# A change to a kernel

A Trainium2 kernel in raw Bass. Each change is traced through the code before it is run; then its result is given, and at the end why.

## The inputs

From the reference program:

~~~python
D_MODEL = 1024
BATCH = 1
SEQ = 256
DEPTH = 2
DEC_BATCH = 1
DEC_SEQ = 1024
PAST_LEN = 256
GRID_W = 64
N_EVEN = (DEPTH + 1) // 2
N_ODD = DEPTH // 2
A_WIDTH = D_MODEL // 2
A_GROUPS = 4
A_GROUP_DIM = A_WIDTH // A_GROUPS
CHUNK = 128
B_HEADS = 4
B_DK = (D_MODEL // 2) // B_HEADS
B_DV = (D_MODEL // 2) // B_HEADS
RET_CHUNK = 128
ROPE_BASE = 10000.0
ROPE_PAIRS_AXIS = B_DK // 4
POOL_WINDOWS = (2, 4, 8, 16)
POOL_GROUPS = len(POOL_WINDOWS)
POOL_DIM = D_MODEL // POOL_GROUPS
D_FF = 4 * D_MODEL
EPS = 1e-6
QK_W = B_HEADS * B_DK
V_W = B_HEADS * B_DV
IN_SPLITS = (A_WIDTH, 2 * A_WIDTH, 2 * A_WIDTH + QK_W, 2 * A_WIDTH + 2 * QK_W,
             2 * A_WIDTH + 2 * QK_W + V_W, 2 * A_WIDTH + 2 * QK_W + 2 * V_W)
IN_WIDTH = 2 * A_WIDTH + 2 * QK_W + 3 * V_W
OUT_WIDTH = A_WIDTH + V_W
kernel_name = "hybrid_gmlp_retention_pool_diffusion_step"
_drawn_inputs = setup_inputs
def setup_inputs(seed: int = 0) -> dict:
    key = jax.random.key(seed)
    ks = jax.random.split(key, 24)
    f32 = jnp.float32
    nrm = lambda k, shape, s: jax.random.normal(k, shape, f32) * s
    gammas = 1.0 - 2.0 ** (-5.0 - jnp.arange(B_HEADS, dtype=f32))
    decay_base = jnp.log(-jnp.log(gammas))
    return {
        "x_prompt": nrm(ks[0], (BATCH, SEQ, D_MODEL), 1.0),
        "x_sample": nrm(ks[1], (DEC_BATCH, DEC_SEQ, D_MODEL), 1.0),
        "state_ret": nrm(ks[2], (DEC_BATCH, N_EVEN, 2, B_HEADS, B_DK, B_DV), 0.5),
        "c": nrm(ks[3], (DEC_BATCH, D_MODEL), 1.0),
        "c_ctx": nrm(ks[4], (D_MODEL,), 1.0),
        "ada_w": nrm(ks[5], (DEPTH, D_MODEL, 6 * D_MODEL), 0.5 * D_MODEL ** -0.5),
        "ada_b": nrm(ks[6], (DEPTH, 6 * D_MODEL), 0.01),
        "norm_mix": 1.0 + nrm(ks[7], (DEPTH, D_MODEL), 0.05),
        "norm_mlp": 1.0 + nrm(ks[8], (DEPTH, D_MODEL), 0.05),
        "mlp_w1": nrm(ks[9], (DEPTH, D_MODEL, D_FF), D_MODEL ** -0.5),
        "mlp_w2": nrm(ks[10], (DEPTH, D_FF, D_MODEL), D_FF ** -0.5),
        "ev_w_in": nrm(ks[11], (N_EVEN, D_MODEL, IN_WIDTH), D_MODEL ** -0.5),
        "ev_w_s": nrm(ks[12], (N_EVEN, A_GROUPS, CHUNK, CHUNK), CHUNK ** -0.5),
        "ev_b_s": 1.0 + nrm(ks[13], (N_EVEN, A_GROUPS, CHUNK), 0.1),
        "ev_vnorm": 1.0 + nrm(ks[14], (N_EVEN, A_GROUPS, A_GROUP_DIM), 0.05),
        "ev_decay": decay_base[None, None, :] + nrm(ks[15], (N_EVEN, 2, B_HEADS), 0.1),
        "ev_w_out": nrm(ks[16], (N_EVEN, OUT_WIDTH, D_MODEL), OUT_WIDTH ** -0.5),
        "od_w_pool": nrm(ks[17], (N_ODD, POOL_GROUPS, POOL_DIM, POOL_DIM), POOL_DIM ** -0.5),
        "od_pool_scale": 1.0 + nrm(ks[18], (N_ODD, D_MODEL), 0.1),
        "final_norm": 1.0 + nrm(ks[19], (D_MODEL,), 0.05),
    }
def setup_inputs(seed=0):
    import zlib
    import numpy as np
    out = dict(_drawn_inputs(seed))
    spreads = {}
    factors = {'ev_b_s': 3.946,
     'ev_vnorm': 7.988,
     'state_ret': 2.749,
     'norm_mlp': 2.959,
     'od_pool_scale': 3.259}
    for name, (base, spread) in spreads.items():
        noise = np.random.default_rng([zlib.crc32(name.encode()), seed]).standard_normal(out[name].shape)
        drawn = base * np.exp(spread * noise) if base else spread * noise
        out[name] = __import__('jax').numpy.asarray(drawn.astype(out[name].dtype))
    for name, factor in factors.items():
        out[name] = (out[name] * factor).astype(out[name].dtype)
    return out
~~~

## The kernel

This version passes the check below. Parts that the changes do not touch are left out, as marked.

~~~python
import numpy as np
import concourse.bass as bass
from concourse import mybir
F32 = mybir.dt.float32
F32R = mybir.dt.float32r
ALU = mybir.AluOpType
ACT = mybir.ActivationFunctionType
P = 128
D = 1024
DT = D // P
SAMPLE, PROMPT = 1024, 256
T = SAMPLE + PROMPT
# ... lines 13 to 19 left out
HT = UC // P
# ... lines 21 to 25 left out
TB = [(0, 512, 1), (512, 512, 1), (1024, 256, 0)]
NTB = len(TB)
# ... lines 28 to 68 left out
END_BLOCKS = (2, 0, 1)
BY_END = [(t, d) for t in END_BLOCKS for d in range(DT)]
BY_OUT = BY_PAIR[:PAIRS * (N_OUT - 1)] + [(t, DT - HT + f) for t in END_BLOCKS for f in range(HT)]
FIRST_TILE = [0, 2, 6, NT]
UNITS = [(nth, g) for nth in range(NTB) for g in range(DT // HT)]
BY_UNIT = [(END_BLOCKS[nth], HT * g + f) for nth, g in UNITS for f in range(HT)]
# ... lines 75 to 118 left out
PLAIN_BLOCKS = (END_BLOCKS, (1, 0, 2))
# ... lines 120 to 166 left out
def after(eng, sem, n):
    if isinstance(n, int) and n <= 0:
        return
    eng.wait_ge(sem, n)
def build(nc, ctx, x_prompt, x_sample, state_ret, c, c_ctx, ada_w, ada_b, norm_mix, norm_mlp, mlp_w1, mlp_w2,
# ... lines 172 to 238 left out
    pH = at("pH", A_M, [P, 2, HT, 512], F32R)
    pL = at("pL", A_M + 8, [P, 2, HT, 512], F32R)
    pF = at("pF", A_M + 16, [P, HT, 512])
# ... lines 242 to 261 left out
    gain = [small(f"gain{q}", [P, DT, 2]) for q in range(4)]
# ... lines 263 to 274 left out
    zt = small("zt", [P, DT, 2])
# ... lines 276 to 314 left out
    S = [[at("SF0", A_AD, [P, HEADS, P]), at("SF1", A_AD + 2, [P, HEADS, P])],
         [at("SB0", A_M + 18, [P, HEADS, P]), at("SB1", A_V + 8, [P, HEADS, P])]]
# ... lines 317 to 319 left out
    bank = [pair[i // 2][:, 512 * (i % 2):512 * (i % 2 + 1)] for i in range(8)]
# ... lines 321 to 343 left out
    xt_mm, xt_ev, x_spilled, ada0_mm, mod_ok, gain_ok = (sem("xt_mm"), sem("xt_ev"), sem("x_spilled"), sem("ada0_mm"),
                                                         sem("mod_ok"), sem("gain_ok"))
# ... lines 346 to 365 left out
    c_mm, p_full, p_hi, p_lo = sem("c_mm"), sem("p_full"), sem("p_hi"), sem("p_lo")
    pool_mm, pool_ev = sem("pool_mm"), sem("pool_ev")
# ... lines 368 to 404 left out
    def ada_turned(tiles, cond):
        if 2 * tiles * P <= 512:
            return ADA_BANK[:, cond * tiles * P:(cond + 1) * tiles * P]
        return (ADA_BANK, ADA_SECOND)[cond][:, 0:tiles * P]
    TURN = {0: 0, 1: 1, 3: 2}
    def shift(q, d, cond):
        return mod[:, q // 2, 3 * DT * (q % 2) + d, cond:cond + 1]
# ... lines 412 to 436 left out
    def chunk_bank(cond):
        return (ADA_BANK, ROW_BANK)[cond][:, 0:ADA_BATCH * P]
# ... lines 439 to 471 left out
    def _(sp):
# ... lines 473 to 609 left out
        def mlp(l):
# ... lines 611 to 699 left out
            def second_loads(s, plain=False):
# ... lines 701 to 708 left out
                for p, name in (("pb", "p"), ("6", "T2"), ("5", "T1"), ("7", "T3"), ("3", "B22"), ("4", "T4")):
                    if plain and name in ("T2", "T3", "T4"):
                        continue
# ... lines 712 to 730 left out
    def _(act):
# ... lines 732 to 742 left out
        def rms(tb):
            n0, n1 = TB[tb][0] // P, (TB[tb][0] + TB[tb][1]) // P
            act.wait_ge(sq_ok, n1)
            nc.scalar.activation(ysum[:, n0:n1, 1], ysum[:, n0:n1, 0], ACT.Sqrt, bias=eps_t[:, :], scale=1.0 / D).then_inc(rms_ok, 1)
# ... lines 747 to 756 left out
        def apply_hi(tb, ds=range(DT)):
            for d in ds:
# ... lines 759 to 762 left out
                nc.scalar.activation(hH[:, d, cols(tb)], hs_b[i % 2][:, 0:TB[tb][1]], ACT.Identity,
                                     bias=shift(0, d, TB[tb][2])).then_inc(h_hi, 1)
# ... lines 765 to 779 left out
        def decay_tables():
# ... lines 781 to 784 left out
            nc.scalar.activation(ned[:, :], dec[:, :], ACT.Copy, scale=-1.0).then_inc(dec_tab, 1)
            act.wait_ge(dec_tab, 2)
            nc.scalar.activation(kd[:, 0:4], ned[:, 0:4], ACT.Exp, scale=csm[:, P:P + 1]).then_inc(dec_tab, 1)
            nc.scalar.activation(kd[:, 4:8], ned[:, 4:8], ACT.Exp, scale=csm[:, P + 1:P + 2]).then_inc(dec_tab, 1)
            nc.scalar.activation(cd[:, :], ned[:, :], ACT.Exp, scale=float(P)).then_inc(dec_tab, 1)
# ... lines 790 to 824 left out
        for ui, (kind, half, _, tok) in enumerate(IN_UNITS):
            for g in range(IN_GROUPS[ui]):
# ... lines 827 to 835 left out
                if ui == 10 and g == 7:
                    act.wait_ge(pos_in, 16)
                    for a in range(4):
                        for h in range(HEADS):
                            e = nc.scalar.activation(tab[:, a, h, :], tab[:, a, h, :], ACT.Exp,
                                                     scale=ned[:, 4 * (a % 2) + h:4 * (a % 2) + h + 1])
# ... lines 842 to 862 left out
                else:
# ... lines 864 to 872 left out
                    else:
# ... lines 874 to 876 left out
                        ev = nc.scalar.activation(qk[:, hd, cols(tb)], src, ACT.Copy,
                                                  scale=float(P) ** -0.5 if kind == "k" else 1.0)
# ... lines 879 to 882 left out
                if ui == 2 and g == 1:
                    act.wait_ge(v_stat, NT)
                    nc.scalar.activation(vmv[:, :, 1], vmv[:, :, 1], ACT.Sqrt, bias=eps_t[:, :]).then_inc(v_sd, 1)
# ... lines 886 to 899 left out
        for k in range(NT + 3):
# ... lines 901 to 905 left out
            n = k - 1
            if 0 <= n < NT:
                act.wait_ge(y_stat, n + 1)
                nc.scalar.activation(rmv[n % 2][:, :, 1], rmv[n % 2][:, :, 1], ACT.Sqrt, bias=eps_t[:, :]).then_inc(y_sd, 1)
            if 0 <= n < NT:
                act.wait_ge(y_nmr, n + 1)
                after(act, bt_mm, n - 1)
                for d in range(2):
                    for h in range(HEADS):
                        j = HEADS * d + h
                        ev = nc.scalar.activation(yn[n % 2][:, d, h, :], bank[2 + 2 * (n % 2) + d][:, h * P:(h + 1) * P],
                                                  ACT.Identity, scale=rmv[n % 2][:, j, 1:2], bias=rnm[n % 2][:, j:j + 1])
                    ev.then_inc(yn_ok, 1)
        act.wait_ge(bt_mm, NT)
        split_static(U_OUT + 1)
        for u in range(N_OUT - 1):
            split_static(U_OUT + 2 + u)
        def tile_square(q, j):
            c, src, dst = STAT[q], tile_pair(q, j)[:, :], (sq_tok if q == 1 else sq_norm)[:, :]
            if q == 2:
                src, dst = tile_rows(END_TILES[j], src), tile_at[END_TILES[j]][0]
            act.wait_ge(n_mm, NT * NTH[q] + j + 1)
            after(act, n_sq, NT * NTH[q] + j)
            nc.scalar.activation(dst, src, ACT.Square, accum_out=ysum[:, j, c:c + 1]).then_inc(n_sq, 1)
        def tile_sd(q, nth):
            c, j0, j1 = STAT[q], FIRST_TILE[nth], FIRST_TILE[nth + 1]
            act.wait_ge(n_sq, NT * NTH[q] + j1)
            nc.scalar.activation(ysum[:, j0:j1, c + 1], ysum[:, j0:j1, c], ACT.Sqrt, bias=eps_t[:, :], scale=1.0 / D).then_inc(n_sd, 1)
        def norm_hi(q, nth, d):
            tb, i = END_BLOCKS[nth], DT * nth + d
            act.wait_ge(n_xg, GRP * MLP_NTH[q] + i + 1)
            nc.scalar.activation(h_part(q, 0, d, tb), XG[q][i % 2][:, 0:TB[tb][1]], ACT.Identity,
                                 bias=shift(q, d, TB[tb][2])).then_inc(h_hi, 1)
        def pool_sd(j):
            c = STAT[2]
            act.wait_ge(n_sq, NT + j + 1)
            nc.scalar.activation(ysum[:, j, c + 1:c + 2], ysum[:, j, c:c + 1], ACT.Sqrt, bias=eps_t[:, :], scale=1.0 / D).then_inc(t_sd, 1)
        def pool_tile_hi(j):
            c = STAT[2]
            act.wait_ge(t_rs, j + 1)
            n = END_TILES[j]
            nc.scalar.activation(tile_at[n][0], tile_rows(n, tile_pair(2, j)), ACT.Copy, scale=ysum[:, j, c + 2:c + 3]).then_inc(t_hi, 1)
        def pooled_hi(n):
            nth, g = UNITS[n]
# ... lines 950 to 959 stand in the diff
        act.wait_ge(gain_ok, 2)
        tile_square(1, 0)
        tile_square(1, 1)
        tile_sd(1, 0)
        for d in range(DT):
            norm_hi(1, 0, d)
        for j in range(2, 6):
            tile_square(1, j)
        tile_sd(1, 1)
        for d in range(DT):
            norm_hi(1, 1, d)
            if d in (2, 3, 5, 6):
                tile_square(1, (2, 3, 5, 6).index(d) + 6)
        tile_sd(1, 2)
        def mlp(l):
            def plain_group(ch, g):
                tb, f = PLAIN_BLOCKS[ch][g // HT], g % HT
                name, w = PLAIN_NAME[(f, tb)], TB[tb][1]
                dst = out1["p"][:, f * UC:(f + 1) * UC] if tb == 2 else out1[name][:, :]
                act.wait_ge(m_mm, first_mm(l, ch) + g + 1)
                if ch > 0:
                    if name == "B12":
                        act.wait_ge(m_dve, first_dve(l, ch - 1) + 2)
                    else:
                        act.wait_ge(*out_done(l, "p" if tb == 2 else name, ch))
                        act.wait_ge(m_dve, first_dve(l, ch - 1) + {"B11": 1, "B22": 3, "B21": 4}.get(name, 1))
                nc.scalar.activation(dst, bank[g][:, 0:w], ACT.Relu).then_inc(m_act, 1)
                act.wait_ge(m_act, first_act(l, ch) + 2 * g + 1)
                nc.scalar.activation(dst, dst, ACT.Square).then_inc(m_act, 1)
            def quarter_hi(i):
                g = G_ORDER[i]
                for k in range(HD):
                    act.wait_ge(g_full, 5 * HD * l + HD * G_FULL[g] + k + 1)
                    nc.scalar.activation(gH[g][:, k, :], gF[g][:, k, :], ACT.Copy).then_inc(g_hi, 1)
            def sum1_hi(ch, i):
                act.wait_ge(q_add, q_at(l, ch) + i)
                nc.scalar.activation(qsH[l][0][:, i - 1, :], s4[:, :] if i == 4 else qsF[l][0][:, i - 1, :], ACT.Copy).then_inc(q_hi, 1)
            def copied(dst, src):
                nc.scalar.activation(dst[:, :], src[:, :], ACT.Copy).then_inc(m_act, 1)
            def relu_squared(dst, src, at):
                nc.scalar.activation(dst, src, ACT.Relu).then_inc(m_act, 1)
                act.wait_ge(m_act, at)
                nc.scalar.activation(dst, dst, ACT.Square).then_inc(m_act, 1)
            def w2_high(s, c, part):
# ... lines 1004 to 1131 left out
        act.wait_ge(gain_ok, 6)
        for n in range(len(UNITS)):
# ... lines 1134 to 1161 left out
        for j in range(NT):
# ... lines 1163 to 1165 left out
            nc.scalar.activation(ysum[:, j, 1:2], ysum[:, j, 0:1], ACT.Sqrt, bias=eps_t[:, :], scale=1.0 / D).then_inc(yt_sd, 1)
    @block.gpsimd
    def _(pool):
# ... lines 1169 to 1178 left out
        def rotate_cos(hd):
            pool.wait_ge(rope_in, 16)
            pool.wait_ge(swap_in[hd % 2], 32 * (hd // 2 + 1))
            nc.gpsimd.tensor_tensor(qk[:, hd, 0:SAMPLE], qk[:, hd, 0:SAMPLE], rope[:, 0, :], ALU.mult).then_inc(rot_c, 1)
# ... lines 1183 to 1210 left out
        for k in range(NT + 2):
            if k < NT:
                after(pool, y_mm, 2 * (k - 1))
                for d in range(2):
                    nc.gpsimd.tensor_tensor(qd[k % 2][:, d, :, :], qk[:, 0:HEADS, k * P:(k + 1) * P], tab[:, 2 + d, :, :],
                                            ALU.mult).then_inc(qd_ok, 1)
            n = k - 2
            if n >= 0:
# ... lines 1219 to 1221 left out
                nc.gpsimd.tensor_tensor(y1, y1, gt[n % 2][:, 1, :, :].rearrange("p a n -> p (a n)"), ALU.mult).then_inc(gm_b, 1)
                pool.wait_ge(gm_b, n + 1)
                pool.wait_ge(gm_f, n + 1)
                nc.gpsimd.tensor_tensor(y0, y0, y1, ALU.add).then_inc(b_ok, 1)
# ... lines 1226 to 1229 left out
        def band_tables():
# ... lines 1231 to 1240 left out
            for i, c0 in enumerate((PADW, P)):
                nc.gpsimd.tensor_tensor(bandE[i][:, :, :], bandT[:, :, c0:c0 + PADW], edges[:, :, i, :], ALU.mult).then_inc(band_step, 1)
# ... lines 1243 to 1264 left out
        def mlp(l):
            def quarter_add(full, tb, d, k):
                pool.wait_ge(h_lo, GRP * (l + 2) if tb == 1 else GRP * (l + 1) + DT + d + 1)
                nc.gpsimd.tensor_tensor(full[:, k, :], h_part(2 * l + 1, 0, d, tb).bitcast(F32), h_part(2 * l + 1, 1, d, tb).bitcast(F32),
                                        ALU.add).then_inc(g_add, 1)
# ... lines 1270 to 1273 left out
            def next_sums(ch, c, m0=None):
# ... lines 1275 to 1281 left out
                nc.gpsimd.tensor_tensor(f1, a21, a22, ALU.add).then_inc(q_add, 1)
# ... lines 1283 to 1304 left out
            def sum2(s, i, cs=range(2)):
                for c in cs:
# ... lines 1307 to 1310 left out
                    a, b, op = {1: (a21, a22, ALU.add), 2: (f[0], a11, ALU.subtract), 3: (a11, a21, ALU.subtract),
# ... lines 1312 to 1335 left out
                sum2(s + 1, 4)
            pool.wait_ge(w_lo, U_MLP[l] + 1)
            pool.wait_ge(pool_ev, GRP) if l else pool.wait_ge(out_ev, PAIRS * (N_OUT - 1))
            for k in range(HD):
                quarter_add(full00, 0, k, k)
            split_lo(U_MLP[l] + 1, (U_MLP[l] + 1) % 2)
            for k in range(HD):
                quarter_add(full01, 1, k, k)
            for k in range(HD):
                quarter_add(full11, 1, HD + k, k)
            pool.wait_ge(g_add, 3 * HD * (l + 1))
            pool.wait_ge(m_mm, first_mm(l, 1) + HT)
            next_sums(2, 0)
            with pool.Fori(1, NSUP - 1) as s:
                first_pass(s, 0)
                first_pass(s, 1)
            first_pass(NSUP - 1, 0)
            first_pass(NSUP - 1, 1)
            w2_low(0, 0, 0)
            w2_low(0, 0, 1)
            pool.wait_ge(w2_raw[0], W2_BASE[l] + 16)
            for i, p in ((1, "5"), (2, "6"), (3, "7")):
                pool.wait_ge(m_mm, first_mm(l, NCH - 1) + M_AT[p])
                sum2(0, i, (0,))
            sum2(0, 4, (0,))
            sum2_lo(0, S_LOW[:2], (0,))
            w2_low(0, 1, 0)
            sum2_lo(0, S_LOW[2:3], (0,))
            w2_low(0, 1, 1)
            pool.wait_ge(w2_raw[1], W2_BASE[l] + 16)
            for i in (1, 2, 3, 4):
                sum2(0, i, (1,))
            sum2_lo(0, S_LOW[3:], (0,))
            sum2_lo(0, S_LOW, (1,))
            second_pass(0)
            with pool.Fori(1, NSUP - 2) as s:
                second_pass(s)
            second_pass(NSUP - 2, plain=True)
            w2_low(NSUP - 1, 0, 1)
            w2_low(NSUP - 1, 1, 1)
        mlp(0)
        band_tables()
        pool_weights()
        for n in range(4):
            w = TB[END_BLOCKS[UNITS[n][0]]][1]
            for f in range(HT):
                pool.wait_ge(p_hi, HT * n + f + 1)
                nc.gpsimd.tensor_tensor(pL[:, n % 2, f, 0:w], pF[:, f, 0:w], pH[:, n % 2, f, 0:w].bitcast(F32),
                                        ALU.subtract).then_inc(p_lo, 1)
        mlp(1)
    @block.vector
    def _(dve):
        V = nc.vector
        def rstd(tb):
            n0, n1 = TB[tb][0] // P, (TB[tb][0] + TB[tb][1]) // P
            dve.wait_ge(rms_ok, tb + 1)
            V.reciprocal(ysum[:, n0:n1, 2], ysum[:, n0:n1, 1]).then_inc(rstd_ok, 1)
        def gains(q):
            l, m = q // 2, q % 2
            v0 = (32 if m else 16) + DT * l
            V.scalar_tensor_tensor(out=gain[q][:, :, :], in0=mod[:, l, 3 * DT * m + DT:3 * DT * m + 2 * DT, :], scalar=1.0,
                                   in1=vec[:, v0:v0 + DT].unsqueeze(2).to_broadcast([P, DT, 2]),
                                   op0=ALU.add, op1=ALU.mult).then_inc(gain_ok, 1)
        def mods(l, j0, j1, nth):
            dve.wait_ge(a_col, 2 * (BATCHES_IN if nth == 2 else BATCHES_L0))
            V.tensor_tensor(mod[:, l, j0:j1, :], mod[:, l, j0:j1, :],
                            adab[:, NMOD * l + j0:NMOD * l + j1].unsqueeze(2).to_broadcast([P, j1 - j0, 2]),
                            ALU.add).then_inc(mod_ok, 1)
            dve.wait_ge(mod_ok, nth)
        def batch_columns(b):
            l, j0, tiles = ada_tiles(b)
            for cond in range(2):
                dve.wait_ge(a_mm, 2 * b + cond + 1)
                V.tensor_reduce(out=mod[:, l, j0:j0 + tiles, cond],
                                in_=ada_turned(tiles, cond).rearrange("p (j n) -> p j n", j=tiles),
                                op=ALU.add, axis=mybir.AxisListType.X).then_inc(a_col, 1)
        def x_evict(tb, d):
            i = DT * tb + d
            dve.wait_ge(xt_mm, i + 1)
            V.tensor_copy(X[:, d, cols(tb)], x_bank(tb, d)[:, 0:TB[tb][1]]).then_inc(xt_ev, 1)
        def pair_mods(p):
            dve.wait_ge(row_mm, p + 1)
            js = slice(2 * p, 2 * p + 2)
            V.tensor_tensor(mod[:, 0, 0:2 * DT, :].rearrange("p (s j) c -> p s j c", s=2)[:, :, js, :],
                            ADA_BANK[:, 0:4 * DT].rearrange("p (s j c) -> p s j c", s=2, c=2)[:, :, js, :],
                            adab[:, 0:2 * DT].rearrange("p (s j) -> p s j", s=2)[:, :, js].unsqueeze(3).to_broadcast([P, 2, 2, 2]),
                            ALU.add).then_inc(pair_mod if p < 3 else mod_ok, 1)
            dve.wait_ge(pair_mod, p + 1) if p < 3 else dve.wait_ge(mod_ok, 1)
            V.scalar_tensor_tensor(out=gain[0][:, js, :], in0=mod[:, 0, DT + 2 * p:DT + 2 * p + 2, :], scalar=1.0,
                                   in1=vec[:, 16 + 2 * p:18 + 2 * p].unsqueeze(2).to_broadcast([P, 2, 2]),
                                   op0=ALU.add, op1=ALU.mult).then_inc(pair_gain if p < 3 else gain_ok, 1)
            dve.wait_ge(pair_gain, p + 1) if p < 3 else dve.wait_ge(gain_ok, 1)
        def modulated(tb, d):
            w, cond = TB[tb][1:]
# ... lines 1430 to 1436 left out
            V.scalar_tensor_tensor(out=hs_b[i % 2][:, 0:w], in0=X[:, d, cols(tb)], scalar=gain[0][:, d, cond:cond + 1],
                                   in1=x_row(tb)[:, 0:w], op0=ALU.mult, op1=ALU.mult).then_inc(hs_ok, 1)
        def lower(tb, d):
            w, cond = TB[tb][1:]
            i = DT * tb + d
            dve.wait_ge(h_hi, i + 1)
            V.scalar_tensor_tensor(out=hL[:, d, cols(tb)], in0=hs_b[i % 2][:, 0:w], scalar=shift(0, d, cond),
                                   in1=hH[:, d, cols(tb)].bitcast(F32), op0=ALU.add, op1=ALU.subtract).then_inc(h_lo, 1)
        def ada_part(batch, pr, part, parts, tiles=ADA_BATCH):
# ... lines 1446 to 1452 left out
            for i in range(per * part, per * (part + 1)):
                k, cond = divmod(i, 2)
                acc = ada_acc[pr][:, 0:tiles, cond, :]
                src = ada_st[pr][:, k, 0:tiles * P].rearrange("p (j n) -> p j n", j=tiles)
                if k == 0:
                    V.tensor_scalar(acc, src, sc2[:, k, cond:cond + 1], None, ALU.mult).then_inc(a_acc, 1)
                else:
                    dve.wait_ge(a_acc, ADA_OPS * batch + i - 1)
                    V.scalar_tensor_tensor(out=acc, in0=src, scalar=sc2[:, k, cond:cond + 1], in1=acc,
                                           op0=ALU.mult, op1=ALU.add).then_inc(a_acc, 1)
        def update(mm, n, ev, src, gate_ap, t, d, own=None):
# ... lines 1464 to 1466 left out
            V.scalar_tensor_tensor(out=X[:, d, cols(t)], in0=src[:, 0:TB[t][1]], scalar=gate_ap, in1=X[:, d, cols(t)],
                                   op0=ALU.mult, op1=ALU.add).then_inc(ev, 1)
        def summed_unit(unit, done, first, k0, k1):
            for k in range(k0, k1):
                dve.wait_ge(ada0_in[ada0_half(unit, k)], 16)
                for c in range(2):
                    if k == 0:
                        V.tensor_scalar(ada_sum[unit][:, c, :], ada0(unit)[:, k, :], sc2[:, k, c:c + 1], None,
                                        ALU.mult).then_inc(done, 1)
                    else:
                        dve.wait_ge(done, first + 2 * k + c - 1)
                        V.scalar_tensor_tensor(out=ada_sum[unit][:, c, :], in0=ada0(unit)[:, k, :], scalar=sc2[:, k, c:c + 1],
                                               in1=ada_sum[unit][:, c, :], op0=ALU.mult, op1=ALU.add).then_inc(done, 1)
# ... lines 1480 to 1543 left out
        for n in range(NT):
            for g in range(4):
                a, j = vtok[:, n, g * P:(g + 1) * P], 4 * n + g
                e = V.tensor_scalar(a, a, vmv[:, j, 0:1], vmv[:, j, 1:2], ALU.subtract, ALU.mult)
            e.then_inc(v_norm, 1)
        dve.wait_ge(ws_in, 32)
        for half in range(HT):
            ui = 3 + half
            b = ADA_IN_UNITS[ui]
            for g6 in range(NTB * HT):
# ... lines 1554 to 1558 left out
                V.scalar_tensor_tensor(out=ga[i % 2][:, 0:w].rearrange("p (c i) -> p c i", **chunks),
# ... lines 1560 to 1562 left out
                                       op0=ALU.mult, op1=ALU.add).then_inc(t_ok, 1)
                dve.wait_ge(t_ok, i + 1)
                dve.wait_ge(in_ev, IN_CUM[ui] + g6 + 1)
                V.tensor_tensor(ga[i % 2][:, 0:w], ga[i % 2][:, 0:w], ug[i % 2][:, 0:w], ALU.mult).then_inc(a_ok, 1)
# ... lines 1567 to 1569 left out
        for hd in range(2 * HEADS):
            dve.wait_ge(swap_in[hd % 2], 32 * (hd // 2 + 1))
            V.tensor_tensor(swap[hd % 2][:, :], swap[hd % 2][:, :], rope[:, 1, :], ALU.mult).then_inc(rot_s, 1)
            dve.wait_ge(rot_s, hd + 1)
            dve.wait_ge(rot_c, hd + 1)
            V.tensor_tensor(qk[:, hd, 0:SAMPLE], qk[:, hd, 0:SAMPLE], swap[hd % 2][:, :], ALU.add).then_inc(rot_ok, 1)
# ... lines 1576 to 1583 left out
        for j, st in enumerate(ADVANCE):
            for d in range(2):
                dve.wait_ge(kt_mm, 2 * j + d + 1)
                after(dve, kv_mm, 2 * (j - 2) + d + 1)
                V.tensor_tensor(kx[j % 2][:, d, :, :], bank[4 + d][:, :].rearrange("p (h e) -> p h e", h=HEADS),
                                kd[:, 4 * d:4 * d + 4].unsqueeze(2).to_broadcast([P, HEADS, P]), ALU.mult).then_inc(kx_ok, 1)
            for d in range(2):
# ... lines 1591 to 1596 left out
                for h in range(HEADS):
                    e = V.scalar_tensor_tensor(out=dst[:, h, :], in0=src[:, h, :], scalar=cd[:, 4 * d + h:4 * d + h + 1],
                                               in1=bank[6 + d][:, h * P:(h + 1) * P], op0=ALU.mult, op1=ALU.add)
                e.then_inc(s_ok, 1)
        dve.wait_ge(tab_ok, 2)
        for k in range(NT + 3):
# ... lines 1603 to 1607 left out
            if k < NT:
                dve.wait_ge(sc_mm, k + 1)
                after(dve, y_mm, 2 * (k - 1))
                for d in range(2):
                    V.tensor_tensor(pt_at(k)[:, d, :, :], bank[k % 2][:, :].rearrange("p (h i) -> p h i", h=HEADS),
                                    tab[:, d, :, :], ALU.mult).then_inc(pt_ok, 1)
            m = k - 2
            if 0 <= m < NT:
# ... lines 1616 to 1618 left out
                V.tensor_tensor(y0, y0, gt[m % 2][:, 0, :, :].rearrange("p a n -> p (a n)"), ALU.mult).then_inc(gm_f, 1)
# ... lines 1620 to 1628 left out
                for j in range(2 * HEADS):
                    e = V.bn_aggr(rmv[n % 2][:, j, :], rst[n % 2][:, j, :])
                e.then_inc(y_stat, 1)
            m = k - 3
            if 0 <= m < NT:
                dve.wait_ge(b_hi, m + 1)
                V.tensor_tensor(hL[:, HEADS:DT, m * P:(m + 1) * P], bank[6 + m % 2][:, :].rearrange("p (h i) -> p h i", h=HEADS),
                                hH[:, HEADS:DT, m * P:(m + 1) * P].bitcast(F32), ALU.subtract).then_inc(b_lo, 1)
            if 0 <= n < NT:
                dve.wait_ge(y_sd, n + 1)
                V.reciprocal(rmv[n % 2][:, :, 1], rmv[n % 2][:, :, 1]).then_inc(y_rstd, 1)
                dve.wait_ge(y_rstd, n + 1)
                V.scalar_tensor_tensor(out=rnm[n % 2][:, :], in0=rmv[n % 2][:, :, 0], scalar=-1.0, in1=rmv[n % 2][:, :, 1],
                                       op0=ALU.mult, op1=ALU.mult).then_inc(y_nmr, 1)
        dve.wait_ge(mod_ok, 2)
        def tile_rs(q, nth):
            c, j0, j1 = STAT[q], FIRST_TILE[nth], FIRST_TILE[nth + 1]
            dve.wait_ge(n_sd, NTB * MLP_NTH[q] + nth + 1)
            V.reciprocal(ysum[:, j0:j1, c + 2], ysum[:, j0:j1, c + 1]).then_inc(n_rs, 1)
        def norm_scaled(q, nth, d):
            tb, i = END_BLOCKS[nth], DT * nth + d
            w, cond = TB[tb][1:]
            dve.wait_ge(n_row, NTB * MLP_NTH[q] + nth + 1)
            after(dve, h_lo, GRP * TURN[q] + i - 1 if i > 1 else 0)
            V.scalar_tensor_tensor(out=XG[q][i % 2][:, 0:w], in0=X[:, d, cols(tb)], scalar=gain[q][:, d, cond:cond + 1],
                                   in1=ROW_BANK[:, 0:w], op0=ALU.mult, op1=ALU.mult).then_inc(n_xg, 1)
        def norm_lower(q, nth, d):
            tb, i = END_BLOCKS[nth], DT * nth + d
            dve.wait_ge(h_hi, GRP * TURN[q] + i + 1)
            V.scalar_tensor_tensor(out=h_part(q, 1, d, tb), in0=XG[q][i % 2][:, 0:TB[tb][1]], scalar=shift(q, d, TB[tb][2]),
                                   in1=h_part(q, 0, d, tb).bitcast(F32), op0=ALU.add, op1=ALU.subtract).then_inc(h_lo, 1)
        def norm_tiles(q, nth, d0, d1):
            for d in range(d0, d1):
                norm_scaled(q, nth, d)
                if d > 0:
                    norm_lower(q, nth, d - 1)
            if d1 == DT:
                norm_lower(q, nth, DT - 1)
        def pool_rs(j):
            c = STAT[2]
            dve.wait_ge(t_sd, j + 1)
            V.reciprocal(ysum[:, j, c + 2:c + 3], ysum[:, j, c + 1:c + 2]).then_inc(t_rs, 1)
        def pool_tile_lo(j):
            c, n = STAT[2], END_TILES[j]
# ... lines 1673 to 1678 stand in the diff
                dve.wait_ge(p_hi, HT * n + f + 1)
                V.tensor_tensor(pL[:, n % 2, f, 0:w], pF[:, f, 0:w], pH[:, n % 2, f, 0:w].bitcast(F32),
                                ALU.subtract).then_inc(p_lo, 1)
        def pool_update(n):
            for i in range(HT * n, HT * (n + 1)):
                t, d = BY_UNIT[i]
                update(pool_mm, i + 1, pool_ev, bank[4 + i % HT], gpool[:, d, TB[t][2]:TB[t][2] + 1], t, d)
        def out_update(i):
            t, d = BY_OUT[i]
            if d == 0:
                dve.wait_ge(x_back[t], 16)
            update(out_mm, i + 1, out_ev, bank[OUT_BANK[i]], mod[:, 0, 2 * DT + d, TB[t][2]:TB[t][2] + 1], t, d)
        for i in range(PAIRS * (N_OUT - 1)):
            out_update(i)
            if i in ADA_OUT_AT:
                b, part = ADA_OUT_AT[i]
                ada_part(BATCHES_IN + b, 1, part, 2, ADA_PLACE[BATCHES_IN + b][2])
        for i in range(PAIRS * (N_OUT - 1), PAIRS * N_OUT - 3):
            out_update(i)
        dve.wait_ge(gain_ok, 2)
        for nth in range(NTB):
            tile_rs(1, nth)
            for d in range(DT):
                norm_scaled(1, nth, d)
                if d > 0:
                    norm_lower(1, nth, d - 1)
                if (nth, d) == (0, 4):
                    out_update(PAIRS * N_OUT - 3)
                if (nth, d) == (1, 2):
                    out_update(PAIRS * N_OUT - 1)
            norm_lower(1, nth, DT - 1)
            if nth == 0:
                out_update(PAIRS * N_OUT - 2)
        batch_columns(BATCHES_BEFORE - 1)
        mods(0, 5 * DT, NMOD, 3)
        def finish(j):
            n = LAST_TILES[j]
            dve.wait_ge(yt_sd, j + 1)
            V.reciprocal(ysum[:, j, 2:3], ysum[:, j, 1:2]).then_inc(yt_rstd, 1)
            if j == 0:
                dve.wait_ge(fin_in, 16)
            dve.wait_ge(yt_rstd, j + 1)
            V.scalar_tensor_tensor(out=ytok[n][:, :], in0=pair[END_PAIR[j]][:, :], scalar=ysum[:, j, 2:3], in1=fin[:, :],
                                   op0=ALU.mult, op1=ALU.mult).then_inc(yt_ok, 1)
        def ada_half(n, half):
# ... lines 1724 to 1727 left out
            for i in range(DT * half, DT * (half + 1)):
                k, cond = divmod(i, 2)
                sums = chunk_bank(cond).rearrange("p (j n) -> p j n", j=ADA_BATCH)
                src = chunk_st[:, k - HD * half, :].rearrange("p (j n) -> p j n", j=ADA_BATCH)
                if k == 0:
                    V.tensor_scalar(sums, src, sc2[:, k, cond:cond + 1], None, ALU.mult).then_inc(a_acc, 1)
                else:
                    dve.wait_ge(a_acc, done + i - 1)
                    V.scalar_tensor_tensor(out=sums if k < DT - 1 else chunk_acc[:, cond, :, :], in0=src, scalar=sc2[:, k, cond:cond + 1],
                                           in1=sums, op0=ALU.mult, op1=ALU.add).then_inc(a_acc, 1)
        def ada_chunk_columns(n):
            dve.wait_ge(a_mm, 2 * BATCHES_BEFORE + n + 1)
            js = slice(ADA_BATCH * n, ADA_BATCH * (n + 1)) if isinstance(n, int) else bass.ds(ADA_BATCH * n, ADA_BATCH)
            for cond in range(2):
                e = V.tensor_reduce(out=mod[:, 1, js, cond], in_=chunk_bank(cond).rearrange("p (j n) -> p j n", j=ADA_BATCH),
                                    op=ALU.add, axis=mybir.AxisListType.X)
            e.then_inc(a_col, 1)
        def pool_mods():
            dve.wait_ge(a_col, 2 * BATCHES_BEFORE + ADA_CHUNKS)
            V.tensor_tensor(mod[:, 1, :, :], mod[:, 1, :, :], adab[:, NMOD:2 * NMOD].unsqueeze(2).to_broadcast([P, NMOD, 2]),
                            ALU.add).then_inc(mod_ok, 1)
            dve.wait_ge(mod_ok, 4)
            gains(2)
            V.tensor_tensor(gpool[:, :, :], mod[:, 1, 2 * DT:3 * DT, :], vec[:, 56:56 + DT].unsqueeze(2).to_broadcast([P, DT, 2]),
                            ALU.mult).then_inc(gain_ok, 1)
            gains(3)
            dve.wait_ge(band_mm, 1)
            for g in range(len(WINDOWS)):
                z = V.tensor_tensor(zt[:, HT * g:HT * (g + 1), :], mod[:, 1, HT * g:HT * (g + 1), :],
                                    ADA_BANK[:, BAND_COL + 2 * g:BAND_COL + 2 * g + 2].unsqueeze(1).to_broadcast([P, HT, 2]), ALU.mult)
            z.then_inc(gain_ok, 1)
            dve.wait_ge(gain_ok, 6)
        def mlp(l):
            def quarters():
# ... lines 1762 to 1769 left out
                for k in range(HD):
                    dve.wait_ge(g_full, 5 * HD * l + HD + k + 1)
                    V.tensor_tensor(g2[:, k, :], g3[:, k, :], full00[:, k, :], ALU.add).then_inc(g_full, 1)
            def quarter_four(part):
                g2, g4 = gF["G2"], gF["G4"]
                for k in range(HD):
# ... lines 1776 to 1778 left out
                    else:
                        V.tensor_tensor(g4[:, k, :], g4[:, k, :], h_part(2 * l + 1, 1, HD + k, 0).bitcast(F32), ALU.add).then_inc(g_full, 1)
# ... lines 1781 to 1800 left out
            def first_pass(s, c, turned=False):
                ch = 2 * s + c
                m0, a0, d0 = first_mm(l, ch), first_act(l, ch), first_dve(l, ch)
                def total(name, buf, src, p, copy):
                    dve.wait_ge(m_mm, m0 + M_AT[p])
                    dve.wait_ge(m_act, a0 + A_AT[copy])
                    V.tensor_tensor(buf[:, :], buf[:, :], src[:, :], ALU.add).then_inc(m_dve, 1)
                def relu_squared(name, buf):
# ... lines 1809 to 1811 left out
                    V.scalar_tensor_tensor(out=out1[name][:, :], in0=buf[:, :], scalar=0.0, in1=buf[:, :], op0=ALU.max,
                                           op1=ALU.mult).then_inc(m_dve, 1)
# ... lines 1814 to 1854 left out
                        if not (plain and ahead and name == "T2"):
                            mid_low(s + ahead, name)
            quarters()
            dve.wait_ge(m_act, first_act(l, 1))
            mid_sums(0, 0, first_dve(l, 0))
            quarter_lo(0)
            quarter_four(0)
            quarter_lo(1)
            quarter_four(1)
            quarter_lo(2)
            quarter_lo(3)
            dve.wait_ge(m_act, ACT_ALL * l + 12 * PLAIN)
            mid_sums(0, 1, first_dve(l, 1))
            if l == 0:
                first_pass(1, 0)
                first_pass(1, 1, True)
                with dve.Fori(2, NSUP - 1) as s:
                    first_pass(s, 0, True)
                    first_pass(s, 1, True)
            else:
                with dve.Fori(1, NSUP - 1) as s:
                    first_pass(s, 0)
                    first_pass(s, 1)
            first_pass(NSUP - 1, 0, l == 0)
            first_pass(NSUP - 1, 1, l == 0)
            if l == 0:
                ada_chunk_columns(ADA_CHUNKS - 1)
            mid_low(0, "p")
            mid_low(0, "T2")
            second_pass(0)
            with dve.Fori(1, NSUP - 2) as s:
                second_pass(s)
            second_pass(NSUP - 2, plain=True)
            mid_low(NSUP - 1, "T1", 3)
            mid_low(NSUP - 1, "B22", 4)
        mlp(0)
        for i, (t, d) in enumerate(BY_END):
            update(m2_mm[0], M2_END + i + 1, m2_ev[0], bank[CLOSE_BANK[i]], mod[:, 0, 5 * DT + d, TB[t][2]:TB[t][2] + 1], t, d,
                   (m2_ev[0], M2_END))
            if i == 15:
                pool_mods()
            if i in LAST_LO_AT:
                pool_tile_lo(LAST_LO_AT[i])
# ... lines 1898 to 1906 stand in the diff
        V.tensor_tensor(ringL[U_MLP[1] % 2][:, :], stage[:, :], ringH[U_MLP[1] % 2][:, :].bitcast(F32), ALU.subtract).then_inc(w_lo, 1)
        dve.wait_ge(p_lo, HT * 4)
        for n in range(4, len(UNITS)):
            pooled_lo(n)
            if n > 4:
                pool_update(n - 1)
            if n == 6:
                tile_rs(3, 0)
            if n in (7, 8):
                norm_tiles(3, 0, 4 * (n - 7), 4 * (n - 6))
        tile_rs(3, 1)
        norm_tiles(3, 1, 0, 3)
        pool_update(len(UNITS) - 1)
        norm_tiles(3, 1, 3, DT)
        tile_rs(3, 2)
        norm_tiles(3, 2, 0, DT)
        mlp(1)
        for i, (t, d) in enumerate(BY_LAST):
            update(m2_mm[1], M2_END + i + 1, m2_ev[1], bank[LAST_BANK[i % 4]], mod[:, 1, 5 * DT + d, TB[t][2]:TB[t][2] + 1], t, d,
                   (m2_ev[1], M2_END))
            for j in END_DVE_AT.get(i, ()):
                finish(j)
    @block.tensor
    def _(pe):
        def ada_total(batch, pr):
            pe.wait_ge(a_acc, ADA_OPS * (batch + 1))
            after(pe, a_col, 2 * batch)
            _, _, tiles = ada_tiles(batch)
            for cond in range(2):
                for j in range(tiles):
                    mm = nc.tensor.transpose(ada_turned(tiles, cond)[:, j * P:(j + 1) * P], ada_acc[pr][:, j, cond, :], ident)
                mm.then_inc(a_mm, 1)
        def x_transposes(tb, d):
            pe.wait_ge(x_loaded[tb], 16)
            same = DT * tb + d - (4 if tb == 0 else 2)
            if tb == 1 and d < 2:
                pe.wait_ge(row_ok, 4)
            elif tb == 2 and d >= 2:
                pe.wait_ge(xt_act, d - 1)
            else:
                after(pe, xt_ev, same + 1)
            for n in range(TB[tb][1] // P):
                mm = nc.tensor.transpose(x_bank(tb, d)[:, n * P:(n + 1) * P], xtok[tb][:, n, d * P:(d + 1) * P], ident)
# ... lines 1950 to 2151 left out
        def pool_tile(j):
# ... lines 2153 to 2157 left out
            else:
                after(pe, gain_ok, 6 if j else 0)
# ... lines 2160 to 2201 left out
        def ada_chunk_turn(n):
            pe.wait_ge(a_acc, ADA_OPS * (BATCHES_BEFORE + n) + ADA_OPS)
            pe.wait_ge(mod_ok, 3)
            for cond in range(2):
                for j in range(ADA_BATCH):
                    mm = nc.tensor.transpose(chunk_bank(cond)[:, j * P:(j + 1) * P], chunk_acc[:, cond, j, :], ident)
# ... lines 2208 to 2334 left out
                    mm.then_inc(m2_mm[l], 1)
                    if l == 0 and i == 11:
                        pe.wait_ge(band_ok, 1)
                        for g in range(len(WINDOWS)):
                            mm = nc.tensor.matmul(ADA_BANK[:, BAND_COL + 2 * g:BAND_COL + 2 * g + 2], ones[:, :],
                                                  bandM[:, g, HALO // 2:HALO // 2 + 2].bitcast(F32), start=True, stop=True)
                        mm.then_inc(band_mm, 1)
                    if l == 0 and i in LAST_MM_AT:
                        pool_tile(LAST_MM_AT[i])
                    for j in END_MM_AT.get(i, ()) if l else ():
                        tokens(j)
            plain_chunk(0)
            plain_chunk(1)
            if l == 0:
                first_pass(1, 0)
                first_pass(1, 1, True)
                with pe.Fori(2, NSUP - 1) as s:
                    first_pass(s, 0, True)
                    first_pass(s, 1, True)
            else:
                with pe.Fori(1, NSUP - 1) as s:
                    first_pass(s, 0)
                    first_pass(s, 1)
            first_pass(NSUP - 1, 0, l == 0)
            first_pass(NSUP - 1, 1, l == 0)
            if l == 0:
                ada_chunk_turn(ADA_CHUNKS - 1)
            second_pass(0)
            with pe.Fori(1, NSUP - 2) as s:
                second_pass(s)
            second_pass(NSUP - 2)
            last_second()
        mlp(0)
        pe.wait_ge(w_lo, U_POOL + 1)
        wH, wL = (r[:, :].rearrange("p (k n) -> p k n", k=DT) for r in (wpH, wpL))
        def pool_band(n):
            nth, g = UNITS[n]
            tb = END_BLOCKS[nth]
            t0, w, _ = TB[tb]
            pe.wait_ge(t_lo, (2, 7, NT)[nth])
            for f in range(HT):
                d = HT * g + f
                out = bank[2 + f]
                if n == 0:
                    pe.wait_ge(m2_ev[0], M2_END + 22)
                after(pe, p_full, HT * (n - 1) + f + 1)
                terms = []
                for j in range(NT):
                    first_of, last_of = j in (0, NS), j in (NS - 1, NT - 1)
                    a, b = P * j - (0 if first_of else PADW), P * (j + 1) + (0 if last_of else PADW)
                    lo, hi = max(a, t0), min(b, t0 + w)
                    if lo >= hi or (j >= NS) != (tb == 2):
                        continue
                    table = bandS[0] if first_of else bandS[1] if last_of else bandM
                    lhs_h, lhs_l = (tile_half(part, j, d) for part in range(2))
                    terms.append((lo, hi, lhs_h, table[:, g, lo - a:hi - a]))
                    terms.append((lo, hi, lhs_l, table[:, g, lo - a:hi - a]))
                    if first_of:
                        terms.append((P * j, P * j + PADW, lhs_h, bandSL[0][:, g, :]))
                    if last_of:
                        terms.append((P * (j + 1) - PADW, P * (j + 1), lhs_h, bandSL[1][:, g, :]))
                for m, (lo, hi, lhs, rhs) in enumerate(terms):
                    mm = nc.tensor.matmul(out[:, lo - t0:hi - t0], lhs, rhs, start=m == 0, stop=m == len(terms) - 1,
                                          skip_group_check=True)
                mm.then_inc(c_mm, 1)
        def pool_product(n):
            nth, g = UNITS[n]
            w = TB[END_BLOCKS[nth]][1]
            pe.wait_ge(p_lo, HT * (n + 1))
            if n == 0:
                pe.wait_ge(m2_ev[0], M2_ALL)
            for f in range(HT):
                after(pe, pool_ev, HT * (n - 1) + f + 1)
                fs = slice(f * P, (f + 1) * P)
                for k in range(HT):
                    mm = pair_pass(bank[4 + f][:, 0:w], wH[:, HT * g + k, fs], wL[:, HT * g + k, fs], pH[:, n % 2, k, 0:w],
                                   pL[:, n % 2, k, 0:w], k == 0, k == HT - 1)
                mm.then_inc(pool_mm, 1)
        for n in range(len(UNITS) + 1):
            for at_step, step in ((("c", n), pool_band), (("e", n - 1), pool_product)):
                if not 0 <= at_step[1] < len(UNITS):
                    continue
                step(at_step[1])
                if at_step in POOL_TILE_AT:
                    pool_tile(POOL_TILE_AT[at_step])
                norm_step(3, NORM_AT.get(at_step))
        mlp(1)
_INS = ["x_prompt", "x_sample", "state_ret", "c", "c_ctx", "ada_w", "ada_b", "norm_mix", "norm_mlp", "mlp_w1", "mlp_w2",
        "ev_w_in", "ev_w_s", "ev_b_s", "ev_vnorm", "ev_decay", "ev_w_out", "od_w_pool", "od_pool_scale", "final_norm"]
_OUTS = [((1, PROMPT, D), "float32"), ((1, SAMPLE, D), "float32"), ((1, 1, 2, HEADS, P, P), "float32")]
def constants():
    j = np.arange(P, dtype=np.float32)
# ... lines 2427 to 2461 left out
~~~

## The check

Each version is built for the chip and then run in the instruction-level simulator with its race detector on. The run must end, and the outputs must be finite and agree with the reference within bounds. A version can fail by a data race, a semaphore race, a deadlock, NaN or inf, wrong values, a read of memory that it has not written, or a refusal by the build. The simulator fills memory that was never written with NaN and refuses most reads of bytes that still belong to an earlier tile.

## Change 1, to the kernel above

~~~diff
--- before.py
+++ after.py
@@ -950,10 +950,11 @@
             w, cond = TB[END_BLOCKS[nth]][1:]
             for f in range(HT):
                 d = HT * g + f
-                act.wait_ge(c_mm, HT * n + f + 1)
-                after(act, p_lo, HT * (n - 1) + f + 1)
-                nc.scalar.activation(pF[:, f, 0:w], bank[2 + f][:, 0:w], ACT.Identity, scale=gain[2][:, d, cond:cond + 1],
-                                     bias=zt[:, d, cond:cond + 1]).then_inc(p_full, 1)
+                if n >= 4:
+                    act.wait_ge(c_mm, HT * n + f + 1)
+                    after(act, p_lo, HT * (n - 1) + f + 1)
+                    nc.scalar.activation(pF[:, f, 0:w], bank[2 + f][:, 0:w], ACT.Identity, scale=gain[2][:, d, cond:cond + 1],
+                                         bias=zt[:, d, cond:cond + 1]).then_inc(p_full, 1)
                 act.wait_ge(p_full, HT * n + f + 1)
                 after(act, pool_mm, HT * (n - 1))
                 nc.scalar.activation(pH[:, n % 2, f, 0:w], pF[:, f, 0:w], ACT.Copy).then_inc(p_hi, 1)
@@ -1673,6 +1674,16 @@
             dve.wait_ge(t_hi, j + 1)
             V.scalar_tensor_tensor(out=tile_at[n][1], in0=tile_rows(n, tile_pair(2, j)), scalar=ysum[:, j, c + 2:c + 3],
                                    in1=tile_at[n][0].bitcast(F32), op0=ALU.mult, op1=ALU.subtract).then_inc(t_lo, 1)
+        def pooled_full(n):
+            nth, g = UNITS[n]
+            w, cond = TB[END_BLOCKS[nth]][1:]
+            dve.wait_ge(gain_ok, 6)
+            for f in range(HT):
+                d = HT * g + f
+                dve.wait_ge(c_mm, HT * n + f + 1)
+                after(dve, p_lo, HT * (n - 1) + f + 1)
+                V.tensor_scalar(pF[:, f, 0:w], bank[2 + f][:, 0:w], gain[2][:, d, cond:cond + 1], zt[:, d, cond:cond + 1],
+                                ALU.mult, ALU.add).then_inc(p_full, 1)
         def pooled_lo(n):
             w = TB[END_BLOCKS[UNITS[n][0]]][1]
             for f in range(HT):
@@ -1898,9 +1909,12 @@
             if i in LAST_RS_AT:
                 pool_rs(LAST_RS_AT[i])
         pool_rs(5)
+        pooled_full(0)
         pool_tile_lo(5)
         for n in range(4):
             pool_rs(6 + n)
+            if n < 3:
+                pooled_full(n + 1)
             pool_update(n)
             pool_tile_lo(6 + n)
         dve.wait_ge(w_hi, U_MLP[1] + 1)
~~~

### Trace

1. The hunks.
- ACT `pooled_hi(n)`: the eviction of `bank[2 + f]` into `pF`, with its waits on `c_mm` and `p_lo` and its `p_full` increment, now runs only for `n >= 4`. The `pH` copy keeps its waits.
- DVE gains `pooled_full(n)`: waits on `gain_ok`, `c_mm`, `p_lo`; reads PSUM banks 2 and 3, `gain[2]`, `zt`; writes `pF`; increments `p_full`.
- DVE order: `pooled_full(0)` goes between `pool_rs(5)` and `pool_tile_lo(5)`; `pooled_full(n + 1)` goes after `pool_rs(6 + n)` and before `pool_update(n)`, for n = 0, 1, 2.

2. Coverage. `UNITS` pairs three blocks with `DT // HT` groups. The Pool loop `range(4)` with one `w` per unit, and `t_lo (2, 7, NT)[nth]`, fit HT = 2, four units per block, 12 units. DVE makes `pooled_full` for n = 0, 1, 2, 3; ACT makes 4 to 11. Each unit is evicted once, so `p_full` still ends at 24, two per unit.

3. Is the new operand form legal? `V.tensor_scalar(pF, bank, gain, zt, ALU.mult, ALU.add)` has one PSUM tensor input and two `[P, 1]` fp32 pointers of equal dtype. The Trainium skill limits a VectorE instruction to one PSUM tensor input and says pointer scalars do not count. All operands start at partition 0, so the quadrant hazard has no case. The output is `[P, 256]` in fp32 SBUF for n = 0..3 (block 2). The arithmetic is `gain * x + zt`, that of the ACT Identity form. The same positional call appears for `vtok`. Closed.

4. Are `gain[2]` and `zt` ready? `pool_mods()` runs on DVE at i == 15 of the `BY_END` loop, before `pooled_full(0)`. Its increments take `gain_ok` from 2 to 3 (`gains(2)`), 4 (`gpool`), 5 (`gains(3)`) and 6 (last `z`), and it ends in `dve.wait_ge(gain_ok, 6)`. The new wait repeats that. The first three `z` instructions have no increment of their own; the fourth, later on the same engine, carries it and is waited for. Closed by that wait.

5. Can `pF` be overwritten while still read? Its readers for n < 4 are ACT (`pH` copy) and Pool (`pL` subtract). `pooled_full(1)`, f = 0, waits `p_lo >= 1`; f = 1 waits 2. Pool increments `p_lo` on the instruction that reads `pF[:, f]`, after `pool.wait_ge(p_hi, HT * n + f + 1)`, and `p_hi` is raised by the ACT reader. So both reads are over. `pooled_full(3)` waits 5 and 6, likewise. For n = 0 the targets are -1 and 0, and `after` returns.

6. Do the readers see the DVE write? ACT waits `p_full >= 2n + f + 1` before the `pH` copy: 1, 2 for n = 0; 7, 8 for n = 3. Pool waits on `p_hi`, which ACT raises after that wait, so Pool is ordered through ACT. Closed.

7. Two engines now increment `p_full`. Can a wait be met by the wrong one? ACT's first own increment is for n = 4, after its program order passed `act.wait_ge(p_full, 8)` in `pooled_hi(3)`. All eight DVE increments are therefore complete, and DVE never increments it again. ACT's write of `pF` at n = 4 is ordered after DVE's by the same wait. `pool_band(5)` waits 9 and 10, which only ACT can supply. No mixed count exists.

8. PSUM banks 2 and 3. `pool_band(n)` waits `p_full >= HT * (n - 1) + f + 1` before rewriting `bank[2 + f]`: band 1 waits 1, 2; band 4 waits 7, 8. DVE raises these on the reading instruction itself. DVE reads after `c_mm`, carried by the last matmul of that bank. Before band 0, `m2_ev[0] >= M2_END + 22` covers earlier evictions. No printed overlap follows from the change of reader.

9. Does first use of the `pF` bytes by DVE, not ACT, lose an ordering with earlier tenants of `A_M + 16`? `c_mm >= 1` follows PE's own MLP matmuls, `w_lo >= U_POOL + 1` and `t_lo >= 2`. Tile-lo needs `t_hi` from ACT, and DVE already waited for those. Pool's `pool_weights()` stands after its `mlp(0)`. DVE's own earlier work precedes in its queue, its outputs having been consumed through PE. The layout of the earlier tenants and the body of `pool_weights` are left out, so this rests on these chains; nothing printed breaks them.

10. Deadlock at `pooled_full(0)`. It holds back `pool_tile_lo(5)`. It needs band 0, which needs `t_lo >= 2` (tiles 0 and 1), `m2_ev[0] >= M2_END + 22` (the whole `BY_END` loop is already issued on DVE) and the weights. None needs `t_lo` 6. A `pool_tile` placed before band 0 that waited for `t_lo` 6 would break this; `LAST_MM_AT` and the body's waits are left out. `pool_rs(5)` before it needs `t_sd` 6, so ACT's `pool_sd(5)` must not stand behind `pooled_hi(0)`; that ACT loop is left out.

11. Deadlock at `pooled_full(1)`. In DVE order it sits before `pool_update(0)`. PE order is band 0, band 1, product 0. `pool_update(0)` already needed product 0, hence band 1 and `p_lo >= 2`; band 1 needs `p_full` 1, 2, given by `pooled_full(0)`. So the new waits, `c_mm` 3, 4 and `p_lo` 1, 2, are preconditions of what the next DVE instruction awaited anyway, and nothing before product 0 may need `pool_tile_lo(6)`, since that stood behind `pool_update(0)` already. This also covers any `pool_tile` between them.

12. A middle and last trip. `pooled_full(2)` at n = 1 needs band 2, before product 1, and `p_full` 3, 4 from the trip before. `pooled_full(3)` at n = 2 needs band 3, before product 2, and `p_lo` 5, 6. At n = 3, `pool_update(3)` needs product 3, behind band 4; band 4 needs `p_full` 7, 8 (done at n = 2) and `t_lo` 7, given by `pool_tile_lo(6)` at n = 0. Closed.

13. The remaining cycle: `pool_rs(6 + n)` precedes `pooled_full(n + 1)`, so ACT must issue `pool_sd(6 + n)` before it blocks in `pooled_hi(n + 1)`. An ACT order of `pooled_hi(0)`, sd 6, `pooled_hi(1)`, sd 7 satisfies it; those lines are left out. The offset of one in the DVE loop fits that order.

14. Weighing. Values, coverage, operand rules, `pF` reuse, banks and counts close on printed lines. The riskiest new access is DVE's write of the single-buffered `pF`, closed by `after(dve, p_lo, HT * (n - 1) + f + 1)`. The residual risk is a cycle with ACT's hidden order of `pool_sd` against `pooled_hi`; no printed line shows one. The forecast is a pass, with deadlock as the chief alternative.

Verdict before the run: it passes the check (chance of passing: 77 in 100).

### Result

The version passed the check.

## Why change 1 passed

A near version failed with a data race:

~~~text
PsumBankConflict: PSUM bank conflict (core 0): Activation READ(bank1) and the earlier DVE READ(bank1) both use PSUM bank 2, partitions 0-31, and nothing orders them: the earlier instruction is DVE instruction #1680 and engine Activation is only synchronized with DVE instructions through #1679.
[cut]
~~~

From that version to this one:

~~~diff
--- before.py
+++ after.py
@@ -951,13 +951,9 @@
             for f in range(HT):
                 d = HT * g + f
-                act.wait_ge(c_mm, HT * n + f + 1)
-                if n < 4:
-                    after(act, pool_mm, HT * (n - 1))
-                    nc.scalar.activation(pH[:, n % 2, f, 0:w], bank[2 + f][:, 0:w], ACT.Identity, scale=gain[2][:, d, cond:cond + 1],
-                                         bias=zt[:, d, cond:cond + 1]).then_inc(p_hi, 1)
-                    continue
-                after(act, p_lo, HT * (n - 1) + f + 1)
-                nc.scalar.activation(pF[:, f, 0:w], bank[2 + f][:, 0:w], ACT.Identity, scale=gain[2][:, d, cond:cond + 1],
-                                     bias=zt[:, d, cond:cond + 1]).then_inc(p_full, 1)
+                if n >= 4:
+                    act.wait_ge(c_mm, HT * n + f + 1)
+                    after(act, p_lo, HT * (n - 1) + f + 1)
+                    nc.scalar.activation(pF[:, f, 0:w], bank[2 + f][:, 0:w], ACT.Identity, scale=gain[2][:, d, cond:cond + 1],
+                                         bias=zt[:, d, cond:cond + 1]).then_inc(p_full, 1)
                 act.wait_ge(p_full, HT * n + f + 1)
                 after(act, pool_mm, HT * (n - 1))
@@ -1385,5 +1381,4 @@
             w = TB[END_BLOCKS[UNITS[n][0]]][1]
             for f in range(HT):
-                pool.wait_ge(p_full, HT * n + f + 1)
                 pool.wait_ge(p_hi, HT * n + f + 1)
                 nc.gpsimd.tensor_tensor(pL[:, n % 2, f, 0:w], pF[:, f, 0:w], pH[:, n % 2, f, 0:w].bitcast(F32),
@@ -2398,5 +2393,4 @@
                     pe.wait_ge(m2_ev[0], M2_END + 22)
                 after(pe, p_full, HT * (n - 1) + f + 1)
-                after(pe, p_hi, HT * (n - 1) + f + 1 if n <= 4 else 0)
                 terms = []
                 for j in range(NT):
~~~

The easiest place to break was banks 2 and 3, whose reader for units 0 to 3 moved from ACT to DVE. The rule, from the message and the PSUM skill page, is that two engines on one bank and quadrant need an order, reads against reads included.

In the passing version only DVE evicts `bank[2 + f]` for n < 4. ACT's branch is under `if n >= 4:`; for smaller n it reads `pF` in SBUF, after `act.wait_ge(p_full, HT * n + f + 1)`. DVE raises `p_full` on the reading instruction itself, and the next band's matmul waits for it through `after(pe, p_full, HT * (n - 1) + f + 1)`. ACT's own reads from n = 4 come after its wait for `p_full` 8, so all eight DVE reads are over.

In the near version ACT computed `pH` straight from `bank[2 + f]`, beside an eviction to `pF` by another engine, with only the `c_mm` and `pool_mm` waits. Both reads followed the same matmul and nothing ordered them, hence "Activation READ(bank1) and the earlier DVE READ(bank1)" on bank 2. That the DVE read is the `pF` eviction is likely; the message gives only its id, #1680. Taking `pH` from `pF` after `p_full` removes the second PSUM reader.

On a chip. No chip run of this version is shown, and a pass in the simulator leaves that open.

The trace in hindsight. The forecast was right. Steps 7 and 8 decided it: `p_full` 8 is all DVE's before ACT's first own increment, and band n waits for the DVE reads of unit n - 1. Step 6 gives the `p_full` wait before the `pH` copy, but step 8 does not spell out that ACT has no read of `bank[2 + f]` for n < 4, the point the near version broke.

No step of the argument is plainly false, but step 9 says that the layout of the earlier tenants is left out, and one is printed: `SB0` at `A_M + 18`, inside the bytes of `pF`.

Steps 9, 10 and 13 rested on left-out lines, among them the other earlier tenants of the `pF` bytes, `LAST_MM_AT`, and the ACT loop over `UNITS`. The pass settles for the simulator that no cycle between `pool_sd` and `pooled_hi` arises and that no race on the `pF` bytes is reported.

To carry over. When a PSUM eviction moves to another engine, check that the old engine no longer reads that bank, or that a semaphore orders its read; two reads of one bank and quadrant by two engines conflict too if nothing orders them.
